# A change to a kernel

A Trainium2 kernel in Tile for eight cores. Each change is traced through the code before it is run; then its result is given, and at the end why.

## The inputs

From the reference program:

~~~python
D_MODEL = 1024
BATCH = 1
SEQ = 1024
DEPTH = 1
HEAD_DIM = 64
ATTN_HEADS = D_MODEL // 2 // HEAD_DIM
RWKV_HEADS = D_MODEL // 2 // HEAD_DIM
ATTN_WIDTH = ATTN_HEADS * HEAD_DIM
RWKV_WIDTH = RWKV_HEADS * HEAD_DIM
ATTN_BRANCHES = ((128, 1), (512, 4), (2048, 16))
DECAY_LORA = 64
AAA_LORA = 64
GATE_LORA = 128
RWKV_PROJ = 3 * RWKV_WIDTH + DECAY_LORA + AAA_LORA + GATE_LORA
IN_PROJ = 3 * ATTN_WIDTH + RWKV_PROJ
D_FF = 4 * D_MODEL
NORM_EPS = 1e-6
GN_EPS = HEAD_DIM * 1e-5
NEG_INF = -1e30
kernel_name = 'hybrid_dilated_attn_rwkv7_encoder'
_first_inputs = setup_float32
~~~

The reference program's inputs, by name, type and shape, before any split over the cores:

~~~text
x: bfloat16 [1, 1024, 1024]
ln1_g: bfloat16 [1, 1024]
w_in: bfloat16 [1, 1024, 3328]
q_norm_g: bfloat16 [1, 64]
k_norm_g: bfloat16 [1, 64]
tshift_prev: bfloat16 [1, 1792]
tshift_next: bfloat16 [1, 1792]
rwkv_w0: bfloat16 [1, 2, 512]
rwkv_w2: bfloat16 [1, 2, 64, 512]
rwkv_a0: bfloat16 [1, 2, 512]
rwkv_a2: bfloat16 [1, 2, 64, 512]
rwkv_g2: bfloat16 [1, 128, 512]
rwkv_k_k: bfloat16 [1, 512]
rwkv_k_a: bfloat16 [1, 512]
rwkv_r_k: bfloat16 [1, 8, 64]
rwkv_gn_w: bfloat16 [1, 512]
rwkv_gn_b: bfloat16 [1, 512]
w_out: bfloat16 [1, 1024, 1024]
ln2_g: bfloat16 [1, 1024]
w_up: bfloat16 [1, 1024, 4096]
w_down: bfloat16 [1, 4096, 1024]
~~~

## The kernel

This version passes the check below. Parts that the changes do not touch are left out, as marked.

~~~python
import numpy as np
import ml_dtypes
import concourse.bass as bass
import concourse.tile as tile
from concourse import mybir
from concourse.kernels.custom_comms.mesh import tile_mesh_allgather_device, tile_mesh_alltoall_device
DT = mybir.dt
BF, F32 = DT.bfloat16, DT.float32
AF = mybir.ActivationFunctionType
ALU = mybir.AluOpType
AX = mybir.AxisListType
GROUPS = [list(range(8))]
ALL = ("core_a", "core_b", "hbm")
DECAY = float(np.exp(-0.5))
W = 144
NEG = -1e30
def input_shard_spec():
    return {
        "rwkv_w0": (None, None, ALL),
        "rwkv_w2": (None, None, None, ALL),
        "rwkv_a0": (None, None, ALL),
        "rwkv_a2": (None, None, None, ALL),
# ... lines 23 to 29 left out
def _bf(a):
    return np.ascontiguousarray(np.asarray(a, np.float32)).astype(ml_dtypes.bfloat16)
def _tables():
    i64 = np.arange(64)
    ident = np.eye(128)
# ... lines 35 to 47 left out
    i2 = np.vstack([np.eye(64), np.eye(64)])
# ... lines 49 to 57 left out
        lo = 0 if h == 0 else 112
# ... lines 59 to 63 left out
    L = np.where(Cn > 0, np.log(np.maximum(Cn, 1)), NEG)
# ... lines 65 to 68 left out
def kernel(tc, ins, outs):
    from contextlib import ExitStack
    nc = tc.nc
    V, S, G, PE = nc.vector, nc.scalar, nc.gpsimd, nc.tensor
# ... lines 73 to 77 left out
    NOSYNC = mybir.DependencyInfo(mybir.DependencyClass.NoSync, mybir.DependencyReason.DATA)
    SYNC = mybir.DependencyInfo(mybir.DependencyClass.Sync, mybir.DependencyReason.DATA)
    def after(m, q, kind=NOSYNC):
        tc.add_manual_dep(m.ins, q.ins.name, kind, reason="order")
        return m
    last_pe = [None]
    def phases(*groups):
        prev = []
        for g in groups:
            dr = None
            if prev:
                dr = PE.drain()
                for q in prev:
                    after(dr, q)
            cur = []
            for th in g:
                m = th()
                last_pe[0] = m
                if dr is not None:
                    after(m, dr)
                cur.append(m)
            prev = cur
    H = (slice(0, 64), slice(64, 128))
    al = slice(0, 128)
    with ExitStack() as st:
# ... lines 103 to 105 left out
        ma = mst.enter_context(tc.sbuf_pool(name="midA", bufs=1))
# ... lines 107 to 109 left out
        def bk(name, shape=(128, 512), dt=F32):
            return pk.tile(list(shape), dt, name=name, tag="bk")
        def pa(tag, name, shape, dt=F32):
            return pk.tile(list(shape), dt, name=name, tag=tag, bufs=1)
        cb = cp.tile([128, cb_np.shape[1]], BF, name="cb")
        nc.scalar.dma_start(out=cb[:, 0:128], in_=cb_d[:, 0:128])
        xv = ins["x"][0].rearrange("(j p) d -> p j d", p=128)
        xt = [ep.tile([128, 1024], BF, name=f"x{j}") for j in range(8)]
        nc.scalar.dma_start(out=xt[0][:], in_=xv[:, 0, :])
        g1 = cp.tile([128, 16], BF, name="g1")
        nc.scalar.dma_start(out=g1[:, 0:8], in_=ins["ln1_g"][0].rearrange("(k p) -> p k", p=128))
        cols = cp.tile([128, 16], BF, name="cols")
        V.memset(cols[:], 0.0)
        tsv = (ins["tshift_prev"][0], ins["tshift_next"][0])
        colL = cp.tile([128, 4], BF, name="colL")
        for i in range(2):
            nc.scalar.dma_start(out=colL[:, 2 * i:2 * i + 2], in_=tsv[i][1536:1792].rearrange("(a p) -> p a", p=128))
        wi = wp.tile([128, 8, 640], BF, name="wi", tag="wi")
# ... lines 128 to 130 left out
        x_sb = cp.tile([128, 1024], BF, name="x_sb")
        nc.sync.dma_start(out=x_sb[:], in_=ins["x"][0][bass.ds(pid * 128, 128)])
        xe = ep.tile([2, 1024], BF, name="xe")
        em = ep.tile([2, 1], BF, name="em")
# ... lines 135 to 137 left out
        def hcol(dst, base):
            return nc.sync.dma_start(out=wi[:, :, dst:dst + 64], in_=wv[:, :, bass.ds(pid * 64 + base, 64)])
# ... lines 140 to 148 left out
        w2a = cp.tile([64, 2, 64], BF, name="w2a")
        w0r = cp.tile([1, 128], BF, name="w0r")
        a2t = cp.tile([128, 2, 64], BF, name="a2t")
# ... lines 152 to 158 left out
        bias = ma.tile([128, 2240], BF, name="bias")
        ident = cb[:, 0:128]
# ... lines 161 to 164 left out
        i2 = cb[:, 960:1024]
        ones = cb[:, 1024:1152]
        eps = cp.tile([128, 4], F32, name="eps")
# ... lines 168 to 170 left out
        colf = cp.tile([128, 16], F32, name="colf")
        c0 = cp.tile([128, 4], F32, name="c0")
        diag = cp.tile([128, 4, 3, 128], BF, name="diag")
        last_sig = [None]
        def act_l(m):
            if last_sig[0] is not None:
                after(m, last_sig[0])
            return m
        def rsqrt(out, in_, tmp, scale, e):
            n = out.shape[0]
            act_l(S.activation(tmp, in_, AF.Ln, bias=eps[0:n, e:e + 1], scale=scale))
            return act_l(S.activation(out, tmp, AF.Exp, scale=-0.5))
# ... lines 183 to 195 left out
        E = mybir.EngineType
        man = ExitStack()
        man.enter_context(tc.manual_schedule(engines={E.PE, E.Activation, E.DVE, E.Pool}))
        NE = "natural_log_exp_and_others"
        g1f = ep.tile([128, 8], F32, name="g1f")
        ss = ep.tile([128, 3, 2], F32, name="ss")
        V.memset(ss[:, 0, :], 1.0)
        hl = ep.tile([128, 2, 2], BF, name="hl")
        mine = ep.tile([128, 258], BF, name="mine")
        lora = ma.tile([128, 8, 258], BF, name="lora", tag="lora")
        junk = ep.tile([128, 1024], BF, name="junk")
        junkE = ep.tile([2, 1024], F32, name="junkE")
        xTo = ep.tile([128, 8, 130], BF, name="xTo")
        xT = wp.tile([128, 8, 1024], BF, name="xT", tag="xT")
        rstdB = ma.tile([128, 1024], F32, name="rstdB")
        tags = ("so", "sx", "pT", "op")
        tp_ = [[bk(f"tp0{i}", (128, 2, 512), BF) for i in range(4)], None]
        def xtr(j):
            if j == 4:
                tp_[1] = [pa(tags[i], f"tp1{i}", (128, 2, 512), BF) for i in range(4)]
            for k in range(8):
                PE.transpose(tp_[j // 4][k // 2][:, k % 2, 128 * (j % 4):128 * (j % 4) + 128], xt[j][:, 128 * k:128 * k + 128], ident)
        def xev(half):
            for k in range(8):
                o = xT[:, k, 512 * half:512 + 512 * half]
                i = tp_[half][k // 2][:, k % 2, :]
                if k % 3 == 2:
                    S.activation(o, i, AF.Copy, scale=g1f[:, k:k + 1])
                else:
                    V.tensor_scalar(out=o, in0=i, scalar1=g1f[:, k:k + 1], scalar2=None, op0=ALU.mult)
# ... lines 226 to 240 left out
        V.tensor_scalar(out=ss[0:2, 2, 1:2], in0=ss[0:2, 2, 1:2], scalar1=em[:], scalar2=None, op0=ALU.mult)
        V.tensor_copy(hl[:, 0, :], ss[:, 2, :])
        V.tensor_tensor(out=hl[:, 1, :], in0=ss[:, 2, :], in1=hl[:, 0, :], op=ALU.subtract)
# ... lines 244 to 256 left out
        rbS = ep.tile([128, 130], F32, name="rbS")
        S.copy(rbS[:], rbo[:])
        uL = ep.tile([128, 2, 130], BF, name="uL")
        V.tensor_tensor(out=uL[:], in0=lps[:], in1=rbS[:].unsqueeze(1).to_broadcast([128, 2, 130]), op=ALU.mult)
# ... lines 261 to 271 left out
        after(nc.sync.dma_start(out=cb[:, 128:], in_=cb_d[:, 128:]), msg, SYNC)
        after(hcol(512, 0), msg, SYNC)
        after(hcol(576, 512), msg, SYNC)
        after(nc.sync.dma_start(out=bias[:], in_=b_d[bass.ds(pid, 1)].rearrange("a p f -> (a p) f")), msg, SYNC)
# ... lines 276 to 278 left out
        g2t = cp.tile([128, 64], BF, name="g2t")
        G.dma_start(out=g2t[:], in_=ins["rwkv_g2"][0])
        gnb = cp.tile([128, 2, 64], BF, name="gnb")
# ... lines 282 to 290 left out
        def proj(c, name, hh, tag=None):
            ps = pa(tag, f"{name}{hh}", (128, 512)) if tag else bk(f"{name}{hh}")
            for k in range(8):
                PE.matmul(ps[:], wi[:, k, c:c + 128], xT[:, k, 512 * hh:512 + 512 * hh], start=(k == 0), stop=(k == 7))
            return ps
        U = {}
        def evac_u(g, ps, hh):
            V.tensor_tensor(out=U[g][:, 1 + 512 * hh:513 + 512 * hh], in0=ps[:], in1=rstdB[:, 512 * hh:512 + 512 * hh], op=ALU.mult)
        def proj_u(g, c, hh, tag=None):
            if hh == 0:
                U[g] = ma.tile([128, 1026], BF, name=f"U{g}")
                V.memset(U[g][:, 0:1], 0.0)
                V.memset(U[g][:, 1025:1026], 0.0)
            return proj(c, f"pj{g}", hh, tag)
# ... lines 305 to 315 left out
        oneka = cp.tile([128, 1], F32, name="oneka")
        V.tensor_scalar(out=oneka[:], in0=colf[:, 10:11], scalar1=-1.0, scalar2=1.0, op0=ALU.mult, op1=ALU.add)
        def shift(g, rows, name, M=128):
            ts = [bk(f"{name}{hh}") for hh in range(2)]
            for hh in range(2):
                for i, o in ((0, 1), (1, 0), (2, 2)):
                    PE.matmul(ts[hh][0:M, :], diag[rows, g, i, 0:M], U[g][rows, o + 512 * hh:o + 512 * hh + 512], start=(i == 0), stop=(i == 2))
            return ts
# ... lines 324 to 327 left out
        sig = ma.tile([128, 8, 128], BF, name="sig", tag="sig")
        af = ma.tile([128, 1024], BF, name="af", tag="af")
# ... lines 330 to 343 left out
        for lp, w in ((li, 0), (le, 1)):
            for q in range(2):
                for b in range(4):
                    for d in range(2):
                        PE.matmul(lp[q][H[d], 128 * b:128 * b + 128], sig[:, 4 * q + b, 64 * d:64 * d + 64], tri[:, d, 128 * w:128 * w + 128], start=True, stop=True)
        k_ps = shift(2, H[1], "k_ps")
        kr = ma.tile([128, 1024], BF, name="kr", tag="kr")
        sq = ma.tile([64, 1024], BF, name="sq", tag="sq")
        ff = ma.tile([128, 1024], BF, name="ff", tag="ff")
        kt = ma.tile([128, 1024], BF, name="kt")
        for q in range(2):
            V.tensor_scalar(out=hv(kr, q), in0=k_ps[q][:], scalar1=colf[:, 9:10], scalar2=None, op0=ALU.mult)
            V.tensor_tensor(out=hv(sq, q), in0=hv(kr, q)[0:64], in1=hv(kr, q)[0:64], op=ALU.mult)
            G.tensor_scalar(out=hv(ff, q), in0=hv(af, q), scalar1=colf[:, 10:11], scalar2=oneka[:], op0=ALU.mult, op1=ALU.add)
        eL = ma.tile([128, 1024], BF, name="eL", tag="eL")
        eN = ma.tile([128, 1024], BF, name="eN", tag="eN")
        eP = ma.tile([128, 1024], BF, name="eP", tag="eP")
        eh = ma.tile([128, 16], F32, name="eh")
        for q in range(2):
            act_l(S.activation(hv(eP, q), le[q][:], AF.Exp, scale=-DECAY))
            act_l(S.activation(hv(eN, q), li[q][:], AF.Exp, scale=DECAY))
        for q in range(2):
            act_l(S.activation(hv(eL, q), li[q][:], AF.Exp, scale=-DECAY))
        for q in range(2):
            lc = li[q][:].rearrange("p (c t) -> p c t", c=8)
            act_l(S.activation(eh[0:64, 8 * q:8 * q + 8], lc[0:64, :, 63], AF.Exp, scale=-DECAY))
            act_l(S.activation(eh[64:128, 8 * q:8 * q + 8], lc[64:128, :, 0], AF.Exp, scale=-DECAY))
        for q in range(2):
            V.tensor_tensor(out=hv(kt, q), in0=k_ps[q][:], in1=hv(ff, q), op=ALU.mult)
        evac_u(3, proj_u(3, 384, 0), 0)
        sk = bk("sk", (128, 8))
        for b in range(8):
            PE.matmul(sk[:, b:b + 1], sq[:, 128 * b:128 * b + 128], ones[0:64, 0:1], start=True, stop=True)
        rnt = ma.tile([128, 8], F32, name="rnt")
        rnc = ma.tile([128, 8], BF, name="rnc")
        rsqrt(rnc[:], sk[:], rnt[:], 1.0, 1)
        pj31 = proj_u(3, 384, 1, "sx")
        rk_ = [bk("rk0", (128, 4, 128)), bk("rk1", (128, 4, 128))]
        for b in range(8):
            PE.matmul(rk_[b // 4][:, b % 4, :], rnc[:, b:b + 1].to_broadcast([128, 128]), ident, start=True, stop=True)
        pq = [proj(512, "pjqk", q, ("so", "op")[q]) for q in range(2)]
        c8 = lambda a: a.rearrange("p (c t) -> p c t", c=8)
        cq = lambda q: slice(8 * q, 8 * q + 8)
        AR = ma.tile([128, 16, 2, 64], BF, name="AR")
        kk = ma.tile([128, 1024], BF, name="kk", tag="bA")
        bb = ma.tile([128, 1024], BF, name="bb", tag="bB")
        be = ma.tile([128, 16, 64], BF, name="be")
        ka = ma.tile([128, 16, 64], BF, name="ka")
        rkt = ma.tile([128, 1024], BF, name="rkt")
        for q in range(2):
            G.tensor_tensor(out=ka[:, cq(q), :], in0=c8(hv(kt, q)), in1=c8(hv(eN, q)), op=ALU.mult)
        for q in range(2):
            V.tensor_tensor(out=hv(kk, q), in0=hv(kr, q), in1=rk_[q][:].rearrange("p a b -> p (a b)"), op=ALU.mult)
            V.tensor_tensor(out=AR[:, cq(q), 0, :], in0=c8(hv(kk, q)), in1=c8(hv(eP, q)), op=ALU.mult)
            V.tensor_tensor(out=hv(bb, q), in0=hv(kk, q), in1=hv(af, q), op=ALU.mult)
            V.tensor_tensor(out=be[:, cq(q), :], in0=c8(hv(bb, q)), in1=c8(hv(eN, q)), op=ALU.mult)
# ... lines 400 to 403 left out
        def prod(name, lhs, rhs, n=64, c0_=0, add=None):
            h = 512 // n
            ts = [bk(f"{name}_{i}", [128, h, n]) for i in range(2)]
            def mm(i, d, c):
                cc = c0_ + i * h + c
                r = []
                ext = add is not None and i == 1
                r.append(lambda: PE.matmul(ts[i][H[d], c, :], lhs(d, cc), rhs(d, cc), start=True, stop=not ext))
                if ext:
                    r.append(lambda: PE.matmul(ts[i][H[d], c, :], ident[H[d], H[d]], add(d, cc), start=False, stop=True))
                return r
            A = [f for c in range(h) for i, d in ((0, 0), (1, 1)) for f in mm(i, d, c)]
            B = [f for c in range(h) for i, d in ((0, 1), (1, 0)) for f in mm(i, d, c)]
            return ts, A, B
        def tprod(name, src):
            ts = [bk(f"{name}_{i}", [128, 8, 64], BF) for i in range(2)]
            def mm(i, d, c):
                return lambda: PE.transpose(ts[i][H[d], c, :], src(d, 8 * i + c), ident[H[d], H[d]])
            return ts, [mm(i, d, c) for c in range(8) for i, d in ((0, 0), (1, 1))], [mm(i, d, c) for c in range(8) for i, d in ((0, 1), (1, 0))]
        def go(*ps):
            phases([f for p in ps for f in p[1]], [f for p in ps for f in p[2]])
            return [p[0] for p in ps]
        def vcopy(dst, ts, h=8):
            V.tensor_copy(dst[:, 0:h, :], ts[0][:])
            S.copy(dst[:, h:2 * h, :], ts[1][:])
        V2 = ma.tile([128, 16, 64], BF, name="V2")
        Ab = mp.tile([128, 16, 128], BF, name="Ab")
        Ak = ma.tile([128, 16, 128], BF, name="Ak", tag="lora")
        RR = mp.tile([128, 16, 2, 64], BF, name="RR")
        bt = ma.tile([128, 16, 64], BF, name="bt", tag="af")
        kT_ = ma.tile([128, 16, 64], BF, name="kT_", tag="eP")
        Bm = ma.tile([128, 16, 64], BF, name="Bm", tag="sig")
        TT = ma.tile([128, 16, 64], BF, name="TT0", tag="eN")
        qraw = ma.tile([128, 1024], F32, name="qraw")
        rS = mp.tile([128, 1024], BF, name="rS")
        gt = mp.tile([128, 8, 64], BF, name="gt")
        e2 = ma.tile([128, 16], F32, name="e2")
        cat = cp.tile([128, 1024], BF, name="cat")
        mA = maskA.unsqueeze(1).to_broadcast([128, 4, 128])
        mAh = lambda u: maskA[:, 64 * u:64 * u + 64].unsqueeze(1).to_broadcast([128, 8, 64])
        mB = maskB.unsqueeze(1).to_broadcast([128, 8, 64])
        ARr = lambda d, c: AR[H[d], c].rearrange("p a t -> p (a t)")
        at_ = lambda d, c: AR[H[d], c, 0, :]
        be_ = lambda d, c: be[H[d], c, :]
        Pn = lambda d, c: Bm[H[d], c, :]
        Pt = lambda d, c: Ab[H[d], c, 0:64]
        def qkevac(q, ps):
            V.tensor_tensor(out=hv(qraw, q), in0=ps[:], in1=rstdB[:, 512 * q:512 + 512 * q], op=ALU.mult)
        wo = wp.tile([128, 8, 1024], BF, name="wo")
        wuA = [wp.tile([128, 8, 512], BF, name=f"wu{q}") for q in range(5)]
        wuv = ins["w_up"][0].rearrange("(k p) n -> p k n", p=128)
        after(nc.sync.dma_start(out=wo[0:64], in_=ins["w_out"][0, 0:512].rearrange("(r p) n -> p r n", p=64)), zm, SYNC)
        after(nc.sync.dma_start(out=wo[64:128], in_=ins["w_out"][0, 512:1024].rearrange("(r p) n -> p r n", p=64)), zm, SYNC)
# ... lines 457 to 459 left out
        qsq = tp.tile([128, 1024], BF, name="qsq")
        qrn = tp.tile([128, 1024], F32, name="qrn")
        qT = tp.tile([64, 4, 256], BF, name="qT")
        kT = tp.tile([64, 4, 256], BF, name="kT")
        vown = tp.tile([128, 8, 64], BF, name="vown")
        voth = tp.tile([72, 8, 2, 64], BF, name="voth")
        qkg = cp.tile([64, 3], F32, name="qkg")
        (abt, bmt) = go(prod("ab", be_, at_), prod("bm", at_, be_))
        qkevac(0, pq[0])
        S.activation(hv(qsq, 0), hv(qraw, 0), AF.Square)
        evac_u(3, pj31, 1)
        qkevac(1, pq[1])
        S.activation(hv(qsq, 1), hv(qraw, 1), AF.Square)
        V.tensor_tensor(out=Ab[:, 0:8, 0:64], in0=abt[0][:], in1=mAh(0), op=ALU.mult)
        V.tensor_tensor(out=Bm[:, 0:8, :], in0=bmt[0][:], in1=mB, op=ALU.mult)
        V.tensor_tensor(out=Ab[:, 8:16, 0:64], in0=abt[1][:], in1=mAh(0), op=ALU.mult)
        V.tensor_tensor(out=Bm[:, 8:16, :], in0=bmt[1][:], in1=mB, op=ALU.mult)
        r_ps = [pa("pT", "r_ps0", (128, 512)), pa("sx", "r_ps1", (128, 512))]
        wb = [r_ps[1]]
        def warm(n):
            for _ in range(n):
                PE.matmul(wb[-1][:, 256:512], ident, cb[:, 320:576], start=True, stop=True)
        warm(6)
        sqk = [pa("so", "sqk0", (128, 512)), pa("op", "sqk1", (128, 512))]
        for q in range(2):
            for i, o in ((0, 1), (1, 0), (2, 2)):
                PE.matmul(r_ps[q][:], diag[H[0], 2, i, :], U[2][H[0], o + 512 * q:o + 512 * q + 512], start=(i == 0), stop=(i == 2))
            S.copy(hv(rS, q), r_ps[q][:])
            G.tensor_tensor(out=AR[:, cq(q), 1, :], in0=c8(hv(rS, q)), in1=c8(hv(eL, q)), op=ALU.mult)
            PE.matmul(sqk[q][:], onesbd, hv(qsq, q), start=True, stop=True)
        for q in range(2):
            G.tensor_tensor(out=hv(rkt, q), in0=hv(rS, q), in1=hv(kt, q), op=ALU.mult)
            rsqrt(hv(qrn, q), sqk[q][:], hv(qrn, q), 1.0 / 64, 0)
        V.tensor_copy(qkg[:, 0:2], cols[0:64, 12:14])
        V.tensor_scalar(out=qkg[:, 2:3], in0=qkg[:, 0:1], scalar1=qkg[:, 1:2], scalar2=0.125, op0=ALU.mult, op1=ALU.mult)
        def qkT(hh):
            pv = lambda a, b: a.rearrange("p (s r) -> p s r", r=4)[b, 128 * hh:128 * hh + 128, :]
            o = lambda t: t[:, :, 128 * hh:128 * hh + 128].rearrange("p r s -> p s r")
            V.tensor_tensor(out=o(kT), in0=pv(qraw, H[1]), in1=pv(qrn, H[1]), op=ALU.mult)
            V.scalar_tensor_tensor(out=o(qT), in0=pv(qraw, H[0]), scalar=qkg[:, 2:3], in1=pv(qrn, H[0]), op0=ALU.mult, op1=ALU.mult)
        t5 = wp.tile([128, 8, 640], BF, name="wu5", tag="wi")
        nc.sync.dma_start(out=t5[:, :, 0:512], in_=wuv[:, :, 2560:3072])
        t67 = wp.tile([128, 8, 1024], BF, name="wu67", tag="xT")
        nc.sync.dma_start(out=t67[:], in_=wuv[:, :, 3072:4096])
        wu.extend([lambda k, q: t5[:, k, 128 * q:128 * q + 128], lambda k, q: t67[:, k, 128 * q:128 * q + 128], lambda k, q: t67[:, k, 512 + 128 * q:640 + 128 * q]])
        def ev_tr(ts, dst):
            V.tensor_copy(dst[:, 0:8, :], ts[0][:])
            S.copy(dst[:, 8:16, :], ts[1][:])
        def p_ak(q):
            return prod(f"ak{q}", lambda d, c: ka[H[d], c, :], ARr, n=128, c0_=8 * q)
        def ev_ak(q, ts):
            for i in range(2):
                o = Ak[:, 8 * q + 4 * i:8 * q + 4 * i + 4, :]
                S.copy(o, ts[i][:])
                G.tensor_tensor(out=o, in0=o, in1=mA, op=ALU.mult)
        vcS = mp.tile([128, 8, 64], BF, name="vcS")
        def v_mm():
            vc = pa("op", "vc", (128, 8, 64))
            for b in range(8):
                for i, o in ((0, 1), (1, 0), (2, 2)):
                    PE.matmul(vc[:, b, :], U[3][0:64, o + 128 * b:o + 128 * b + 128], diag[0:64, 3, i, 0:64], start=(i == 0), stop=(i == 2))
            return vc
        def v_ev(vc):
            S.copy(vcS[:], vc[:])
            for d in range(2):
                for u in range(2):
                    G.tensor_copy(V2[H[d], u:16:2, :], vcS[H[u], :, :])
        gw = {}
        def gate0():
            bon_ps = pa("op", "bon", (128, 8))
            for b in range(8):
                PE.matmul(bon_ps[:, b:b + 1], rkt[:, 128 * b:128 * b + 128], cols[:, 11:12], start=True, stop=True)
            gw["bon"] = mp.tile([128, 8], F32, name="bon")
            V.tensor_copy(gw["bon"][:], bon_ps[:])
        def gate2():
            pre = mp.tile([128, 8, 64], F32, name="pre")
            G.tensor_tensor(out=pre[:], in0=vcS[:], in1=gw["bon"][:].unsqueeze(2).to_broadcast([128, 8, 64]), op=ALU.mult)
            gw[0] = gwg = mp.tile([128, 8, 64], BF, name="gwg")
            G.tensor_tensor(out=gwg[:], in0=gt[:], in1=gnb[:, 0:1, :].to_broadcast([128, 8, 64]), op=ALU.mult)
            gw[1] = preb = mp.tile([128, 8, 64], BF, name="preb")
            G.tensor_tensor(out=preb[:], in0=pre[:], in1=gnb[:, 1:2, :].to_broadcast([128, 8, 64]), op=ALU.add)
            G.tensor_tensor(out=preb[:], in0=preb[:], in1=gt[:], op=ALU.mult)
        b_own = bias[:, 0:512].rearrange("p (h f) -> p h f", h=2)
        b_oth = bias[:, 512:2240].rearrange("p (h d f) -> p h d f", h=2, d=6)
        lsum = tp.tile([128, 8], F32, name="lsum")
        on = tp.tile([128, 8, 64], BF, name="on")
        W_, banks = {}, {}
        others = lambda r: [q for q in range(4) if q != r]
        def scores(i):
            sx = pa("sx", f"sx{i}", [128, 432])
            r, h = divmod(i, 2)
            lo_ = 0 if h == 0 else 112
            so = pa("so", f"so{i}", [128, 512])
            wb.append(so)
            qq = qT[:, r, 128 * h:128 * h + 128]
            PE.matmul(so[:, 0:256], qq, kT[:, r, :], start=True, stop=True)
            for u, q in enumerate(others(r)):
                PE.matmul(sx[:, W * u:W * u + W], qq, kT[:, q, lo_:lo_ + W], start=True, stop=True)
            W_["s", i] = so, sx
        def softmax(i):
            r, h = divmod(i, 2)
            so, sx = W_["s", i]
            sb = t2.tile([128, 688], F32, name=f"sb{i}", tag="sb")
            mx = t2.tile([128, 3], F32, name=f"mx{i}", tag="mx")
            V.tensor_tensor_reduce(out=sb[:, 0:256], in0=so[:, 0:256], in1=b_own[:, h, :], scale=1.0, scalar=-3e38, op0=ALU.add, op1=ALU.max, accum_out=mx[:, 0:1])
            W_["sb", i] = sb, mx
        def softmax2(i):
            r, h = divmod(i, 2)
            so, sx = W_["s", i]
            sb, mx = W_["sb", i]
            V.tensor_tensor_reduce(out=sb[:, 256:688], in0=sx[:, 0:432], in1=b_oth[:, h, 3 - r:6 - r, :].rearrange("p d f -> p (d f)"), scale=1.0, scalar=-3e38, op0=ALU.add, op1=ALU.max, accum_out=mx[:, 1:2])
            V.tensor_scalar(out=mx[:, 2:3], in0=mx[:, 0:1], scalar1=mx[:, 1:2], scalar2=-1.0, op0=ALU.max, op1=ALU.mult)
        def sexp(i):
            sb, mx = W_["sb", i]
            pe_ = t2.tile([128, 688], BF, name=f"pe{i}", tag="pe")
            act_l(S.activation(pe_[:], sb[:], AF.Exp, bias=mx[:, 2:3], accum_out=lsum[:, i:i + 1]))
            W_["pe", i] = pe_
        def ptr(i, u):
            pe_ = W_["pe", i]
            if u == 0:
                W_["pT", i] = pa("pT", f"pT{i}", [128, 8, 128], BF)
                for b in range(2):
                    PE.transpose(W_["pT", i][:, b, :], pe_[:, 128 * b:128 * b + 128], ident)
            for b in ((0, 1), (2, 3, 4, 5))[u]:
                PE.transpose(W_["pT", i][0:72, 2 + b, :], pe_[:, 256 + 72 * b:256 + 72 * b + 72], ident)
        def ptev(i):
            pT = W_["pT", i]
            pts = t2.tile([128, 8, 128], BF, name=f"pts{i}", tag="pts")
            S.copy(pts[:, 0:2, :], pT[:, 0:2, :])
            V.tensor_copy(pts[0:72, 2:8, :], pT[0:72, 2:8, :])
            W_["pts", i] = pts
        def pv_(i):
            r, h = divmod(i, 2)
            pts = W_["pts", i]
            banks[i] = pa("op", f"o{i}", [128, 64])
            op_ = banks[i][:]
            for b in range(2):
                PE.matmul(op_, pts[:, b, :], vown[:, 2 * r + b, :], start=(b == 0), stop=False)
            for b in range(6):
                PE.matmul(op_, pts[0:72, 2 + b, :], voth[:, 2 * others(r)[b // 2] + h, b % 2, :], start=False, stop=(b == 5))
        def onev(i):
            op_ = banks[i][:]
            rl = t2.tile([128, 1], F32, name=f"rl{i}", tag="rl")
            V.reciprocal(rl[:], lsum[:, i:i + 1])
            S.activation(on[:, i, :], op_, AF.Copy, scale=rl[:])
        def o_tr(h):
            oT_ = W_["oT", h] = pa("pT", f"oT{h}", [128, 4, 128], BF)
            for r in range(4):
                PE.transpose(oT_[0:64, r, :], on[:, 2 * r + h, :], ident)
        def o_ev(h):
            V.tensor_copy(cat[0:64, 512 * h:512 * h + 512].rearrange("c (p r) -> c r p", r=4), W_["oT", h][0:64, :, :])
        V.memset(e2[:], 0.0)
        def tt(lev):
            oT, Pk = TT, Pn
            return prod(f"tt{lev}", Pk, lambda d, c: oT[H[d], c, :])
        def ttev(lev, ts):
            t = ma.tile([128, 16, 64], BF, name=f"TT{lev + 1}", tag=("eL", "eN")[lev % 2])
            for u in range(2):
                V.tensor_tensor(out=t[:, 8 * u:8 * u + 8, :], in0=ts[u][:], in1=TT[:, 8 * u:8 * u + 8, :], op=ALU.add)
            return t
        def newP(lev):
            return ma.tile([128, 16, 64], BF, name=f"P{lev}", tag=("bA", "bB")[lev % 2])
        def evPT(lev, ts):
            t = mp.tile([128, 16, 64], BF, name=f"PT{lev}", tag="PT", bufs=2)
            S.copy(t[:, 0:8, :], ts[0][:])
            V.tensor_copy(t[:, 8:16, :], ts[1][:])
            return lambda d, c: t[H[d], c, :]
        of = lambda t: lambda d, c: t[H[d], c, :]
        tsP, tsT = go(prod("p0", Pt, Pn), prod("pt0", Pn, Pt))
        P = newP(0)
        vcopy(P[:], tsP)
        V.tensor_tensor(out=TT[:], in0=i2.unsqueeze(1).to_broadcast([128, 16, 64]), in1=Ab[:, :, 0:64], op=ALU.subtract)
        Pt = evPT(0, tsT)
        Pn = of(P)
        gps_ = pa("sx", "g_ps", (128, 8, 64))
        for b in range(8):
            PE.matmul(gps_[:, b, :], lora[:, b, 128:256], g2t[:], start=True, stop=True)
        S.copy(gt[:], gps_[:])
        vo_ps = pa("pT", "vo", [128, 8, 64], BF)
        vx_ps = pa("so", "vx", [72, 16, 64], BF)
        uv = U[3][64:128, 1:1025].rearrange("p (s r) -> p s r", r=4)
        for r in range(4):
            for h in range(2):
                i = 2 * r + h
                PE.transpose(vo_ps[:, i, :], uv[:, 128 * h:128 * h + 128, r], ident[64:128, 64:128])
                for b in range(2):
                    s0_ = (0 if h == 0 else 112) + 72 * b
                    PE.transpose(vx_ps[:, 2 * i + b, :], uv[:, s0_:s0_ + 72, r], ident[64:128, 64:128])
        S.copy(vown[:], vo_ps[:])
        qkT(0)
        p_bt = lambda: tprod("trbt", be_)
        p_kt = lambda: tprod("trkt", lambda d, c: ka[H[d], c, :])
        second = [lambda: [prod("pt1", Pn, Pt), tprod("trat", at_)], lambda: [prod("pt2", Pn, Pt), p_ak(0)],
                  lambda: [prod("pt3", Pn, Pt), p_ak(1)], lambda: [p_bt(), p_kt()]]
        for lev in range(5):
            i = lev - 1
            nxt = prod(f"p{lev + 1}", Pt, Pn) if lev < 4 else prod("akv", lambda d, c: Ak[H[d], c, 0:64], lambda d, c: V2[H[d], c, :])
            tsTT, tsP = go(tt(lev), nxt)
            if lev > 1:
                ptr(i - 1, 0)
                ptr(i - 1, 1)
            TT = ttev(lev, tsTT)
            if lev == 4:
                S.copy(RR[:, 0:8, 1, :], tsP[0][:])
                S.copy(RR[:, 8:16, 1, :], tsP[1][:])
                ptev(i - 1)
                scores(i)
                warm(3)
                pv_(i - 1)
                softmax(i)
                softmax2(i)
                (tsr,) = go(prod("ar", be_, lambda d, c: AR[H[d], c, 1, :]))
                V.tensor_tensor(out=Ab[:, 0:8, 64:128], in0=tsr[0][:], in1=mAh(1), op=ALU.mult)
                S.copy(Ab[:, 8:16, 64:128], tsr[1][:])
                G.tensor_tensor(out=Ab[:, 8:16, 64:128], in0=Ab[:, 8:16, 64:128], in1=mAh(1), op=ALU.mult)
                onev(i - 1)
                sexp(i)
                scores(4)
                warm(2)
                softmax(4)
                softmax2(4)
                break
            P = newP(lev + 1)
            S.copy(P[:, 0:8, :], tsP[0][:])
            S.copy(P[:, 8:16, :], tsP[1][:])
            tsA, tsB = go(*second[lev]())
            if lev > 1:
                ptev(i - 1)
            if i >= 0:
                scores(i)
            if lev == 0:
                vc = v_mm()
            if lev > 1:
                pv_(i - 1)
            if lev < 3:
                Pt = evPT(lev + 1, tsA)
            Pn = of(P)
            if lev == 0:
                ev_tr(tsB, RR[:, :, 0, :])
                v_ev(vc)
                V.tensor_copy(voth[:].rearrange("p a c b -> p (a c) b"), vx_ps[:])
                qkT(1)
            elif lev < 3:
                ev_ak(lev - 1, tsB)
            else:
                ev_tr(tsA, bt[:])
                ev_tr(tsB, kT_[:])
            if i >= 0:
                softmax(i)
                softmax2(i)
            if lev > 1:
                onev(i - 1)
            if i >= 0:
                sexp(i)
                warm(1)
        V.tensor_tensor(out=e2[0:64, 0:15], in0=eh[0:64, 0:15], in1=eh[0:64, 1:16], op=ALU.mult)
        V.tensor_tensor(out=e2[64:128, 1:16], in0=eh[64:128, 1:16], in1=eh[64:128, 0:15], op=ALU.mult)
        Xn = mp.tile([128, 16, 128], BF, name="Xn")
        tsx = go(*[prod(f"x{q}", lambda d, c: TT[H[d], c, :], lambda d, c: RR[H[d], c].rearrange("p a t -> p (a t)"), n=128, c0_=8 * q) for q in range(2)])
        ptr(3, 0)
        ptr(3, 1)
        for q in range(2):
            V.tensor_scalar_mul(Xn[:, 8 * q:8 * q + 4, :], tsx[q][0][:], -1.0)
            S.activation(Xn[:, 8 * q + 4:8 * q + 8, :], tsx[q][1][:], AF.Copy, scale=-1.0)
        sexp(4)
        ptev(3)
        warm(2)
        MT = ma.tile([128, 16, 64], BF, name="MT", tag="sq")
        (ts,) = go(prod("mt", lambda d, c: Xn[H[d], c, 0:64], lambda d, c: bt[H[d], c, :]))
        for u in range(2):
            V.tensor_tensor(out=MT[:, 8 * u:8 * u + 8, :], in0=ts[u][:], in1=i2.unsqueeze(1).to_broadcast([128, 8, 64]), op=ALU.add)
        pv_(3)
        onev(3)
        gps = [bk(f"gps{i}", [128, 8, 64]) for i in range(2)]
        opened = {}
        def into(key, *a, **kw):
            m = PE.matmul(*a, start=key not in opened, skip_group_check=True, **kw)
            if key in opened:
                after(m, opened[key])
            else:
                opened[key] = m
            return m
        def gmm(i, d, c):
            o = gps[i][H[d], c, :]
            cc = 8 * i + c
            if cc == (15 if d == 0 else 0):
                return []
            stop = cc == (0 if d == 0 else 15)
            return [lambda: into(("g", i, d), o, kT_[H[d], cc, :], V2[H[d], cc, :], stop=False),
                    lambda: into(("g", i, d), o, bt[H[d], cc, :], Xn[H[d], cc, 64:128], stop=stop)]
        phases([f for c in range(8) for i, d in ((0, 0), (1, 1)) for f in gmm(i, d, c)],
               [f for c in range(8) for i, d in ((0, 1), (1, 0)) for f in gmm(i, d, c)])
        Hs = ma.tile([128, 16, 64], BF, name="Hs", tag="ff")
        V.memset(Hs[0:64, 0, :], 0.0)
        V.memset(Hs[64:128, 15, :], 0.0)
        QT = ma.tile([128, 16, 64], BF, name="QT", tag="kr")
        def ymm(u):
            for c in (2 * u, 2 * u + 1):
                o = W_["yp"][64 * (c % 2):64 * (c % 2) + 64, c // 2, :]
                into(("y", c % 2), o, Ak[:, c, 64:128], V2[:, c, :], stop=False)
                into(("y", c % 2), o, Ab[:, c, 64:128], Xn[:, c, 64:128], stop=False)
        from functools import partial as F
        T0, T1, TE = (lambda i: F(ptr, i, 0)), (lambda i: F(ptr, i, 1)), (lambda i: F(ptev, i))
        SC, SA, SB, PV, ON, Y = [(lambda fn: lambda i: F(fn, i))(fn) for fn in (scores, softmax, softmax2, pv_, onev, ymm)]
        def q_mm(u):
            if u == 0:
                W_["q"] = prod("qt", lambda d, c: Xn[H[d], c, 0:64], lambda d, c: Ab[H[d], c, 64:128])
                phases(W_["q"][1])
            else:
                phases([], W_["q"][2])
        def q_ev(u):
            V.tensor_tensor(out=QT[:, 8 * u:8 * u + 8, :], in0=W_["q"][0][u][:], in1=AR[:, 8 * u:8 * u + 8, 1, :], op=ALU.add)
            if u:
                W_["yp"] = bk("yp", [128, 8, 64])
        SE, WM = (lambda i: F(sexp, i)), F(warm, 1)
        steps = [[F(gate0), T0(4), T1(4)], [TE(4), SC(5)], [SA(5), PV(4)], [SB(5), ON(4), SE(5), F(q_mm, 0)], [F(q_mm, 1), WM, F(gate2)],
                 [T0(5), F(q_ev, 0)], [T1(5), TE(5), SC(6)], [SA(6), PV(5), F(q_ev, 1)], [SB(6), ON(5), SE(6), Y(0)], [Y(1), Y(2)],
                 [T0(6), Y(3)], [T1(6), TE(6), SC(7)], [SA(7), PV(6), Y(4)], [SB(7), ON(6), SE(7), Y(5)], [Y(6), Y(7), F(o_tr, 0)]]
        for s in range(0, 15):
            for d in range(2):
                c = s if d == 0 else 15 - s
                n = c + 1 if d == 0 else c - 1
                g = gps[c // 8][H[d], c % 8, :]
                if s:
                    PE.matmul(g, MT[H[d], c, :], Hs[H[d], c, :], start=False, stop=True, skip_group_check=True)
                if d == 0:
                    V.tensor_scalar_mul(Hs[H[d], n, :], g, e2[H[d], c:c + 1])
                else:
                    S.activation(Hs[H[d], n, :], g, AF.Copy, scale=e2[H[d], c:c + 1])
            for f in steps[s]:
                f()
        o_ev(0)
        ptr(7, 0)
        ptr(7, 1)
        ptev(7)
        yp = W_["yp"]
        for s in range(16):
            c = (7 - s // 2) if s % 2 == 0 else (8 + s // 2)
            o = yp[64 * (c % 2):64 * (c % 2) + 64, c // 2, :]
            PE.matmul(o, QT[:, c, :], Hs[:, c, :], start=False, stop=True, skip_group_check=True)
        pv_(7)
        st8 = mp.tile([128, 6, 8], F32, name="st8")
        ysq = mp.tile([128, 8, 64], F32, name="ysq", tag="fB")
        yc = mp.tile([128, 8, 64], BF, name="yc")
        yg = mp.tile([128, 8, 64], BF, name="yg")
        yb = mp.tile([128, 8, 64], BF, name="yb")
        S.activation(ysq[:], yp[:], AF.Square)
        onev(7)
        V.reduce_sum(st8[:, 0, :], yp[:], axis=AX.X)
        V.reduce_sum(st8[:, 3, :], ysq[:], axis=AX.X)
        V.tensor_scalar_mul(st8[:, 1, :], st8[:, 0, :], 1.0 / 64)
        V.tensor_tensor(out=st8[:, 2, :], in0=st8[:, 0, :], in1=st8[:, 1, :], op=ALU.mult)
        V.tensor_tensor(out=st8[:, 3, :], in0=st8[:, 3, :], in1=st8[:, 2, :], op=ALU.subtract)
        V.tensor_scalar_max(st8[:, 3, :], st8[:, 3, :], 0.0)
        rsqrt(st8[:, 5, :], st8[:, 3, :], st8[:, 4, :], 1.0 / 64, 2)
        o_tr(1)
        wb.append(pa("op", "idle", (128, 512)))
        warm(16)
        V.tensor_tensor(out=yc[:], in0=yp[:], in1=st8[:, 1, :].unsqueeze(2).to_broadcast([128, 8, 64]), op=ALU.subtract)
        V.tensor_tensor(out=yg[:], in0=yc[:], in1=gw[0][:], op=ALU.mult)
        o_ev(1)
        yT = [pa(("so", "sx")[u], f"yT{u}", [128, 512], BF) for u in range(2)]
        for u in range(2):
            hs = slice(4 * u, 4 * u + 4)
            V.tensor_tensor(out=yg[:, hs, :], in0=yg[:, hs, :], in1=st8[:, 5, hs].unsqueeze(2).to_broadcast([128, 4, 64]), op=ALU.mult)
            V.tensor_tensor(out=yb[:, hs, :], in0=yg[:, hs, :], in1=gw[1][:, hs, :], op=ALU.add)
            for b in range(4):
                PE.transpose(yT[u][64:128, 128 * b:128 * b + 128], yb[:, 4 * u + b, :], ident)
            (S.copy, V.tensor_copy)[u](cat[64:128, 512 * u:512 * u + 512], yT[u][64:128, :])
        warm(18)
        man.close()
        catr = cp.tile([128, 8, 128], BF, name="catr")
        tile_mesh_alltoall_device(tc, catr[:], cat[:].rearrange("p (s f) -> p s f", s=8), replica_groups=GROUPS)
        mst.close()
        with tc.sbuf_pool(name="mlp", bufs=1) as lp_:
            wd = [lp_.tile([128, 4, 1024], BF, name=f"wd{q}") for q in range(8)]
            wdv = ins["w_down"][0].rearrange("(k p) n -> p k n", p=128)
            x2p = [pa(t, f"x2p{t}", (128, 512)) for t in ("so", "sx")]
            g2f = lp_.tile([128, 8], BF, name="g2f")
            V.tensor_copy(g2f[:], g1[:, 8:16])
            for hh in range(2):
                for r in range(8):
                    om = PE.matmul(x2p[hh][:], catr[:, r, :], wo[:, r, 512 * hh:512 * hh + 512], start=(r == 0), stop=(r == 7))
                    if hh == 0 and r == 0:
                        om0 = om
            for q in range(8):
                after(nc.sync.dma_start(out=wd[q][:], in_=wdv[:, 4 * q:4 * q + 4, :]), om0, SYNC)
            x2b = lp_.tile([128, 1024], BF, name="x2b")
            x2 = lp_.tile([128, 1024], F32, name="x2")
            h2 = lp_.tile([128, 8, 128], BF, name="h2")
            for hh in range(2):
                cs = slice(512 * hh, 512 * hh + 512)
                V.tensor_tensor(out=x2b[:, cs], in0=x2p[hh][:], in1=x_sb[:, cs], op=ALU.add)
                hp = bk(f"h2p{hh}", [128, 4, 128], BF)
                for k in range(4):
                    PE.transpose(hp[:, k, :], x2b[:, 512 * hh + 128 * k:512 * hh + 128 * k + 128], ident)
                V.tensor_tensor(out=h2[:, 4 * hh:4 * hh + 4, :], in0=hp[:], in1=g2f[:, 4 * hh:4 * hh + 4].unsqueeze(2).to_broadcast([128, 4, 128]), op=ALU.mult)
            for hh in range(2):
                cs = slice(512 * hh, 512 * hh + 512)
                V.tensor_tensor(out=x2[:, cs], in0=x2p[hh][:], in1=x_sb[:, cs], op=ALU.add)
            ss2 = lp_.tile([128, 4], F32, name="ss2")
            junk2 = lp_.tile([128, 1024], BF, name="junk2")
            S.activation(junk2[:], x2[:], AF.Square, accum_out=ss2[:, 0:1])
            V.tensor_scalar(out=ss2[:, 1:2], in0=ss2[:, 0:1], scalar1=1.0 / 1024, scalar2=1e-6, op0=ALU.mult, op1=ALU.add)
            V.reciprocal(ss2[:, 2:3], ss2[:, 1:2])
            act = lp_.tile([128, 32, 128], BF, name="act")
            for f in range(8):
# ... lines 867 to 870 left out
                rel = lp_.tile([128, 512], F32, name=f"rel{f}", tag="rel", bufs=2)
# ... lines 872 to 874 left out
            for n, nw in enumerate((256, 256, 256, 256)):
# ... lines 876 to 878 left out
                fin = lp_.tile([128, nw], BF, name=f"fin{n}")
                V.scalar_tensor_tensor(out=fin[:], in0=dn[:], scalar=ss2[:, 2:3], in1=x2[:, o0:o0 + nw], op0=ALU.mult, op1=ALU.add)
                full = lp_.tile([128, 8, nw], BF, name=f"full{n}")
                tile_mesh_allgather_device(tc, full[:], fin[:], "R p f -> S p R f", replica_groups=GROUPS)
# ... lines 883 to 885 left out
~~~

## The check

Each version is built for the chip and then run in the instruction-level simulator with its race detector on. The run must end, and the outputs must be finite and agree with the reference within bounds. A version can fail by a data race, a semaphore race, a deadlock, NaN or inf, wrong values, a read of memory that it has not written, or a refusal by the build. The simulator fills memory that was never written with NaN and refuses most reads of bytes that still belong to an earlier tile. Tile gives a tile its slot at its first write; tiles of one tag take their slots in the order in which the code first writes them, while other ready work may be reordered; a deadlock over slots is found when the kernel is built.

## Change 1, to the kernel above

~~~diff
--- before.py
+++ after.py
@@ -714,6 +714,10 @@
                 warm(1)
         V.tensor_tensor(out=e2[0:64, 0:15], in0=eh[0:64, 0:15], in1=eh[0:64, 1:16], op=ALU.mult)
         V.tensor_tensor(out=e2[64:128, 1:16], in0=eh[64:128, 1:16], in1=eh[64:128, 0:15], op=ALU.mult)
+        e2s = ma.tile([128, 8], F32, name="e2s")
+        V.memset(e2s[:], 0.0)
+        V.tensor_copy(e2s[0:64, :], e2[0:64, 0:16:2])
+        V.tensor_copy(e2s[64:128, 0:7], e2[64:128, 2:16:2])
         Xn = mp.tile([128, 16, 128], BF, name="Xn")
         tsx = go(*[prod(f"x{q}", lambda d, c: TT[H[d], c, :], lambda d, c: RR[H[d], c].rearrange("p a t -> p (a t)"), n=128, c0_=8 * q) for q in range(2)])
         ptr(3, 0)
@@ -725,11 +729,21 @@
         ptev(3)
         warm(2)
         MT = ma.tile([128, 16, 64], BF, name="MT", tag="sq")
-        (ts,) = go(prod("mt", lambda d, c: Xn[H[d], c, 0:64], lambda d, c: bt[H[d], c, :]))
-        for u in range(2):
-            V.tensor_tensor(out=MT[:, 8 * u:8 * u + 8, :], in0=ts[u][:], in1=i2.unsqueeze(1).to_broadcast([128, 8, 64]), op=ALU.add)
-        pv_(3)
-        onev(3)
+        eye = lambda d, c: ident[H[d], H[d]]
+        ts, mtA, mtB = prod("mt", lambda d, c: Xn[H[d], c, 0:64], lambda d, c: bt[H[d], c, :], add=eye)
+        mps = pa("op", "m_ps", (128, 8, 64))
+        def mmm(d, j):
+            o = mps[H[d], j, :]
+            return [lambda: PE.matmul(o, bt[H[d], 2 * j, :], Xn[H[d], 2 * j, 0:64], start=True, stop=False),
+                    lambda: PE.matmul(o, eye(d, 0), eye(d, 0), start=False, stop=True)]
+        phases(mtA + [f for j in range(8) for f in mmm(0, j)], mtB + [f for j in range(8) for f in mmm(1, j)])
+        V.tensor_tensor(out=MT[:, 0:8, :], in0=ts[0][:], in1=i2.unsqueeze(1).to_broadcast([128, 8, 64]), op=ALU.add)
+        S.copy(MT[:, 8:16, :], ts[1][:])
+        pair = [ma.tile([128, 16, 64], BF, name=f"pair{u}", tag=("bB", "bA")[u]) for u in range(2)]
+        Mn, MTs = pair[0][:, 0:8, :], pair[0][:, 8:16, :]
+        Gf, MT2 = pair[1][:, 0:8, :], pair[1][:, 8:16, :]
+        S.copy(Mn, mps[:])
+        V.tensor_tensor(out=MTs, in0=MT[:, 1:16:2, :], in1=e2s[:].unsqueeze(2).to_broadcast([128, 8, 64]), op=ALU.mult)
         gps = [bk(f"gps{i}", [128, 8, 64]) for i in range(2)]
         opened = {}
         def into(key, *a, **kw):
@@ -742,13 +756,30 @@
         def gmm(i, d, c):
             o = gps[i][H[d], c, :]
             cc = 8 * i + c
-            if cc == (15 if d == 0 else 0):
+            if d == 0 and cc == 15:
                 return []
             stop = cc == (0 if d == 0 else 15)
             return [lambda: into(("g", i, d), o, kT_[H[d], cc, :], V2[H[d], cc, :], stop=False),
                     lambda: into(("g", i, d), o, bt[H[d], cc, :], Xn[H[d], cc, 64:128], stop=stop)]
         phases([f for c in range(8) for i, d in ((0, 0), (1, 1)) for f in gmm(i, d, c)],
                [f for c in range(8) for i, d in ((0, 1), (1, 0)) for f in gmm(i, d, c)])
+        ptr(4, 0)
+        ptr(4, 1)
+        S.copy(Gf[:, 0:4, :], gps[0][:, 0:8:2, :])
+        V.tensor_copy(Gf[:, 4:8, :], gps[1][:, 0:8:2, :])
+        m2p = pa("sx", "m2p", (128, 8, 64))
+        def m2mm(d, j):
+            return lambda: PE.matmul(m2p[H[d], j, :], Mn[H[d], j, :], MTs[H[d], (j if d == 0 else j - 1) % 8, :], start=True, stop=True)
+        def g2mm(d, j):
+            c = 2 * j + 1 if d == 0 else 2 * j - 1
+            return c // 8, lambda: PE.matmul(gps[c // 8][H[d], c % 8, :], MTs[H[d], c // 2, :], Gf[H[d], j, :], start=False, stop=True, skip_group_check=True)
+        phases([m2mm(0, j) for j in range(8)], [m2mm(1, j) for j in range(8)])
+        S.copy(MT2[:, 0:4, :], m2p[:, 0:4, :])
+        V.tensor_copy(MT2[:, 4:8, :], m2p[:, 4:8, :])
+        g2 = [(d,) + g2mm(d, j) for x in range(7) for d, j in ((0, x), (1, 7 - x))]
+        phases([f for d, b, f in g2 if d == b], [f for d, b, f in g2 if d != b])
+        pv_(3)
+        onev(3)
         Hs = ma.tile([128, 16, 64], BF, name="Hs", tag="ff")
         V.memset(Hs[0:64, 0, :], 0.0)
         V.memset(Hs[64:128, 15, :], 0.0)
@@ -763,34 +794,66 @@
         SC, SA, SB, PV, ON, Y = [(lambda fn: lambda i: F(fn, i))(fn) for fn in (scores, softmax, softmax2, pv_, onev, ymm)]
         def q_mm(u):
             if u == 0:
-                W_["q"] = prod("qt", lambda d, c: Xn[H[d], c, 0:64], lambda d, c: Ab[H[d], c, 64:128])
+                W_["q"] = prod("qt", lambda d, c: Xn[H[d], c, 0:64], lambda d, c: Ab[H[d], c, 64:128], add=lambda d, c: AR[H[d], c, 1, :])
                 phases(W_["q"][1])
             else:
                 phases([], W_["q"][2])
         def q_ev(u):
-            V.tensor_tensor(out=QT[:, 8 * u:8 * u + 8, :], in0=W_["q"][0][u][:], in1=AR[:, 8 * u:8 * u + 8, 1, :], op=ALU.add)
-            if u:
+            if u == 0:
+                V.tensor_tensor(out=QT[:, 0:8, :], in0=W_["q"][0][0][:], in1=AR[:, 0:8, 1, :], op=ALU.add)
+            else:
+                S.copy(QT[:, 8:16, :], W_["q"][0][1][:])
                 W_["yp"] = bk("yp", [128, 8, 64])
         SE, WM = (lambda i: F(sexp, i)), F(warm, 1)
-        steps = [[F(gate0), T0(4), T1(4)], [TE(4), SC(5)], [SA(5), PV(4)], [SB(5), ON(4), SE(5), F(q_mm, 0)], [F(q_mm, 1), WM, F(gate2)],
-                 [T0(5), F(q_ev, 0)], [T1(5), TE(5), SC(6)], [SA(6), PV(5), F(q_ev, 1)], [SB(6), ON(5), SE(6), Y(0)], [Y(1), Y(2)],
-                 [T0(6), Y(3)], [T1(6), TE(6), SC(7)], [SA(7), PV(6), Y(4)], [SB(7), ON(6), SE(7), Y(5)], [Y(6), Y(7), F(o_tr, 0)]]
-        for s in range(0, 15):
+        steps = [[TE(4), SC(5), F(gate0)], [SA(5), PV(4), F(q_mm, 0)], [SB(5), ON(4), F(q_mm, 1), SE(5), F(gate2)], [SC(6), F(q_ev, 0)],
+                 [T0(5), T1(5), SA(6), F(q_ev, 1)], [SB(6), TE(5), SE(6), Y(0), Y(1), PV(5)], [SC(7), ON(5), Y(2), Y(3), T0(6), T1(6)],
+                 [SA(7), TE(6), Y(4), Y(5), Y(6), Y(7), PV(6)]]
+        def put(eng, d, n, c):
+            g = gps[c // 8][H[d], c % 8, :]
+            if eng is V:
+                V.tensor_scalar_mul(Hs[H[d], n, :], g, e2[H[d], c:c + 1])
+            else:
+                S.activation(Hs[H[d], n, :], g, AF.Copy, scale=e2[H[d], c:c + 1])
+        def grow(d, j):
+            PE.matmul(gps[j // 4][H[d], 2 * j % 8, :], MT[H[d], 2 * j, :], Hs[H[d], 2 * j, :], start=False, stop=True, skip_group_check=True)
+        def spread(d, lo, hi):
+            n = slice(2 * lo + 1, 2 * hi, 2) if d == 0 else slice(2 * lo - 1, 2 * hi - 2, 2)
+            i0 = lo % 4
+            V.tensor_tensor(out=Hs[H[d], n, :], in0=gps[lo // 4][H[d], 2 * i0:2 * (i0 + hi - lo) - 1:2, :],
+                            in1=e2[H[d], 2 * lo:2 * hi - 1:2].unsqueeze(2).to_broadcast([64, hi - lo, 64]), op=ALU.mult)
+        for s in range(8):
             for d in range(2):
-                c = s if d == 0 else 15 - s
-                n = c + 1 if d == 0 else c - 1
-                g = gps[c // 8][H[d], c % 8, :]
+                if s == 7 and d == 0:
+                    continue
+                j = s if d == 0 else 8 - s
+                c = 2 * j + 1 if d == 0 else 2 * j - 1
                 if s:
-                    PE.matmul(g, MT[H[d], c, :], Hs[H[d], c, :], start=False, stop=True, skip_group_check=True)
-                if d == 0:
-                    V.tensor_scalar_mul(Hs[H[d], n, :], g, e2[H[d], c:c + 1])
+                    PE.matmul(gps[c // 8][H[d], c % 8, :], MT2[H[d], j, :], Hs[H[d], 2 * j, :], start=False, stop=True, skip_group_check=True)
+                put((V, S)[d], d, c + 1 if d == 0 else c - 1, c)
+            if 1 <= s <= 7:
+                if s != 4:
+                    grow(0, s)
+                    grow(1, 8 - s)
                 else:
-                    S.activation(Hs[H[d], n, :], g, AF.Copy, scale=e2[H[d], c:c + 1])
+                    grow(0, 4)
+            if s == 5:
+                spread(0, 0, 4)
+                spread(1, 5, 8)
             for f in steps[s]:
                 f()
+            if s == 4:
+                grow(1, 4)
+        spread(0, 4, 8)
+        spread(1, 1, 4)
+        spread(1, 4, 5)
+        ptr_first = [T0(7), T1(7)]
+        SB(7)()
+        SE(7)()
+        ON(6)()
+        o_tr(0)
         o_ev(0)
-        ptr(7, 0)
-        ptr(7, 1)
+        for f in ptr_first:
+            f()
         ptev(7)
         yp = W_["yp"]
         for s in range(16):
~~~

### Trace

1. The hunks in order:
 - `e2s`: a new [128,8] F32 tile from `ma`, built from even columns of `e2`.
 - `mt`: gains `add=eye`; a second product `m_ps` goes in tag "op"; `pair` takes tags "bB"/"bA" and holds `Mn`, `MTs`, `Gf`, `MT2`.
 - `gmm`: no longer skips d=1, cc=0.
 - New after it: `ptr(4)`, `m2p` in tag "sx", `g2mm` into `gps`; `pv_(3)`, `onev(3)` move down.
 - `q_mm`/`q_ev`: `add` for bank 1.
 - `steps`: 15 lists become 8; the scan advances two chunks a trip, with `grow` and `spread`; the attention tail moves after the loop.

2. `e2s`. The memset covers all bytes. Row 0:64 takes e2[0,2,..,14], 8 values. Row 64:128 takes `e2[64:128, 2:16:2]`, 7 values, into columns 0..6; column 7 stays 0. `e2` is written by the two products just above. Closed.

3. Algebra of the pairs. The old step is H[c+1] = e2[c]*(G_c + M_c H_c) with `MT` as lhsT, so MT = M^T. `mps` is bt^T Xn + I = M_{2j}, so `Mn` is the untransposed matrix. `MTs[j]` = e2s[j]*MT[2j+1]. Forward: `m2mm(0,j)` gives Mn^T MTs = M_{2j}^T E M_{2j+1}^T, the transpose of the pair matrix. Backward: the pair is 2j then 2j-1, index (j-1)%8, and e2s[j-1] is e2[2j], as needed. For j=0 the index is 7, scaled by the zero column: finite and unused. `g2mm` adds M_{2j+1} E G_{2j} to gps[2j+1], with c//2 = j forward and j-1 backward. Closed.

4. Is everything `Gf` reads written? It reads even chunks 0..14, both halves. d=1, cc=0 is now computed for that reason. Only d=0, cc=15 stays unwritten; `g2mm` visits c=1..13 and the scan's d=0 stops at s=6, c=13. Closed.

5. Accumulation bits. `into` starts each (bank, half) once; the Trainium skill's PSUM page says a start clears a bank over the written quadrants, and halves are disjoint quadrant pairs. The later `start=False` matmuls add to set bits. In `mt` and `m_ps` each column's group finishes before the next column starts in that bank and half. Closed.

6. Identity additions. `ext` holds only for i==1, so `MT` 0:8 still adds `i2` on V and 8:16 is a plain copy; `q_ev(0)` adds AR and `q_ev(1)` copies. `eye` is ident[H[d],H[d]], 64 by 64, on the same rows as the product. Closed.

7. Tags. `P4` on "bA" is last read by tt(4); `P3` on "bB" before that. Both slots are 2048 bytes, as `pair` needs. "op": o2 is read by `onev(2)`, then `m_ps`, read by `S.copy(Mn...)`, then o3, read by `onev(3)`, then `bon`, read in `gate0`, then o4 at step 1. "sx": sx4 is read by `softmax2(4)`, then m2p, then sx5. "pT": pT3 is read by `ptev(3)`, then pT4. At the tail, oT0 is written after `TE(6)` and read by `o_ev(0)` before pT7. `yp` is first written at step 5, after `q_ev(1)` at step 4. No cycle is found.

8. Scan indices. s=0: d=0 puts Hs[2] from c=1; d=1 puts Hs[14] from c=15. s=4: d=0 c=9 reads Hs[8], puts Hs[10]; d=1 j=4, c=7 reads Hs[8], puts Hs[6]. s=7: d=1 c=1 puts Hs[0]. `spread(0,0,4)` fills 1,3,5,7; `spread(1,5,8)` fills 9,11,13 from gps[1] slots 2,4,6; after the loop come 9..15, then 1,3,5, then 7. Every `grow` needed precedes its spread. Hs is complete, with the memset giving its two ends. Values close.

9. Row tiles against banks. A d=0 matmul uses rows 0-63 of the array, d=1 rows 64-127. Could two of them write one bank at once? Every `phases` call separates (0,0),(1,1) from (0,1),(1,0) with `PE.drain()`. The Trainium skill's PSUM page quotes the vendor: different row tiles cannot access the same bank at the same time, and software must order them. Its measurement concerns one bank × quadrant; these halves are different quadrants, which leaves some doubt about silicon.

10. The new groups first. `mt` A: bank ts0 rows 0, ts1 rows 64, `m_ps` rows 0; then a drain and the reverse. `m2p`: d=0, drain, d=1. `g2`: d==b, drain, d!=b; `ptr(4)` uses all rows between `gmm` and `g2`. Closed.

11. The scan by hand, PE order (bank, rows). s=1: c=3 (0, low), c=13 (1, high), grow(0,1) (0, low), grow(1,7) (1, high). s=2 and s=3 keep low in bank 0 and high in bank 1. s=4: c=9 (1, low), c=7 (0, high), `grow(0, 4)` (1, low). grow(1,4) would be (1, high), so it is held until after `steps[4]`, whose `T0(5), T1(5)` use all 128 rows. That side is covered.

12. What follows it? `if s == 4: grow(1, 4)` is the last PE instruction of trip 4: gps[1] slot 0, partitions 64-127, rows 64-127. The next is trip 5, d=0: j=5, c=11, `PE.matmul(gps[c // 8]...)` with c//8 = 1: gps[1] slot 3, rows 0-63. Same bank, other row tile, adjacent on the queue, no drain.

13. Is there a wait that orders them? c=11 needs Hs[0:64,10], put by V in trip 4. V read bank 1 for that put, and `grow(0, 4)` already had to wait for that read, so the value is ready well before grow(1,4). MT2 is older. No reader of bank 1 stands between the two. Tile gives two TensorE instructions queue order only, which its own table says is not enough across row tiles. The TensorE page says matmuls in different row groups run concurrently, about 4 ns apart, so completion in program order does not keep the writes apart. Not closed.

14. Trip 3 to 4 is a milder case: grow(1,5) (1, high), then `scores(6)` with K=64 on low rows, then c=9 (1, low). Four long score matmuls on c=9's own rows come between, and matmuls end in program order, so actual overlap is unlikely there.

15. Engine rules. V `spread` has one PSUM input and one SBUF input, on the same partitions. GpSimd gets no PSUM operand. Closed.

16. Weighing. Values, slots and written bytes close. What stays open is the pair grow(1,4) and c=11 in gps[1], two row tiles in one bank with neither drain nor full-row matmul between. It occurs on every schedule, since PE order is the code's. The doubt is whether disjoint quadrants excuse it; the care taken around `phases` and in deferring `grow(1, 4)` points to the bank as the unit. The forecast is a PSUM bank conflict.

Verdict before the run: it fails with a data race (chance of passing: 30 in 100).

### Result

The version passed the check.

## Why change 1 passed

A near version read memory that it had not written, or went out of bounds:

~~~text
concourse.bass_interp.WorkerFailure: Worker process crashed during simulation: 1 (exit code 1), 2 (exit code 1), 3 (exit code 1), 4 (exit code 1), 5 (exit code 1), 6 (exit code 1), 7 (exit code 1), 8 (exit code 1)
Worker 1 raised RuntimeError: Attempt to read data for psum tensor gps0_1891 (id: 113) accessed memory that's potentially conflicting with
- x0_0_1743 (line 111, id: 105)
(The other workers' errors are in this exception's `raised`, and on stderr.)
~~~

From that version to this one:

~~~diff
--- before.py
+++ after.py
@@ -757,5 +757,5 @@
             o = gps[i][H[d], c, :]
             cc = 8 * i + c
-            if cc == (15 if d == 0 else 0):
+            if d == 0 and cc == 15:
                 return []
             stop = cc == (0 if d == 0 else 15)
~~~

The easiest place to break is the bulk evacuation of the even chunks: `S.copy(Gf[:, 0:4, :], gps[0][:, 0:8:2, :])` takes slots 0, 2, 4, 6 of `gps[0]` on all 128 partitions. Slot 0 on partitions 64-127 is d=1, cc=0. The earlier `gmm` skipped it, harmlessly, because the old scan ran `c = 15 - s` for s up to 14 and stopped at c=1.

The near version kept `if cc == (15 if d == 0 else 0):` beside the new copy. Those 64 columns then still held an older tile of tag "bk". The message names `gps0_1891` as read and `x0_0` as the conflicting earlier tile. It does not name the reading instruction, but no other instruction reads slot 0 of `gps[0]` on partitions 64-127: `put` reads odd slots, and `spread` for d=1 starts at chunk 2. The check's stated rule decides: most reads of bytes that still belong to an earlier tile are refused, and this copy's was. That the value is never used makes no difference: `g2` takes d=1 only for j from 7 to 1, so `Gf[64:128, 0]` feeds no matmul.

`if d == 0 and cc == 15:` fills that slot. The one block still skipped, d=0 cc=15, is odd: the `Gf` copies read even slots only, and d=0 in the scan ends at c=13.

The trace in hindsight. Step 4 checked the place the near version broke and closed it with the right line. The error lies in step 16, which forecasts a failure from the facts of steps 12 and 13; those facts hold. The PE order is read correctly: `grow(1, 4)` writes `gps[1]` on partitions 64-127 from rows 64-127, and c=11 follows on partitions 0-63 from rows 0-63, with no drain between. It was assumed that the bank alone is the unit of conflict and that the check reports this pair.

Step 9 already held the counter-evidence: the measured TensorE collision is for one bank × quadrant, while these outputs share no quadrant. Step 16 nevertheless read the author's drains as proof of the wider rule. The run reported nothing for this pair. The vendor's sentence still speaks of the whole bank, so the chip question stays open (not run). The scan of the kernel before the change has no such neighbours in `gps`: between c=8 of d=1 and c=8 of d=0 stands `PV(5)`, whose `pts[:, b, :]` matmuls use all rows.

Step 10 omits that the `m2p` matmuls also lie between `gmm` and `g2`.

Step 9 is also wrong that every `phases` call separates the two sets with a drain. `phases(W_["q"][1])` has one group and `phases([], W_["q"][2])` has an empty first one, so `prev` is empty and neither emits `PE.drain()`. Between the two halves of `qt` stand only the four 64-row scan matmuls of trip 2.

To carry over. When a bulk PSUM copy replaces per-chunk reads, check every slot and partition half it covers against the blocks that the producer skips, including those whose values are never used.
